# A change to a kernel

A Trainium2 kernel in raw Bass. Each change is traced through the code before it is run; then its result is given, and at the end why.

## The inputs

From the reference program:

~~~python
D_MODEL = 1024
BATCH = 1
SEQ = 512
DEPTH = 1
HEAD_DIM = 64
SB_HEADS = 8
SA_HEADS = 8
SA_KV_HEADS = 2
IDX_HEADS = 8
IDX_DIM = 32
TOPK_MAX = 256
Q_BLOCK = 128
D_FF = 4 * D_MODEL
EPS = 1e-6
SB_W = SB_HEADS * HEAD_DIM
SA_QW = SA_HEADS * HEAD_DIM
SA_KVW = SA_KV_HEADS * HEAD_DIM
IDX_QW = IDX_HEADS * IDX_DIM
SPLIT_SIZES = (SB_W, SB_W, SB_W, SA_QW, SA_KVW, SA_KVW, IDX_QW, IDX_DIM, IDX_HEADS, D_MODEL, D_MODEL)
PROJ_W = SB_W * 3 + SA_QW + 2 * SA_KVW + IDX_QW + IDX_DIM + IDX_HEADS + 2 * D_MODEL
kernel_name = "hybrid_stickbreak_dsa_gated_block"
_drawn_inputs = setup_inputs
def setup_inputs(seed: int = 0) -> dict:
    key = jax.random.key(seed)
    ks = jax.random.split(key, 16)
    L = DEPTH
    def nrm(k, shape, fan_in):
        return jax.random.normal(k, shape, jnp.float32) * (fan_in ** -0.5)
    def gain(k, shape):
        return 1.0 + 0.02 * jax.random.normal(k, shape, jnp.float32)
    return {
        "x": jax.random.normal(ks[0], (BATCH, SEQ, D_MODEL), jnp.float32),
        "norm_mix": gain(ks[1], (L, D_MODEL)),
        "w_in": nrm(ks[2], (L, D_MODEL, PROJ_W), D_MODEL),
        "q_norm_sb": gain(ks[3], (L, HEAD_DIM)),
        "k_norm_sb": gain(ks[4], (L, HEAD_DIM)),
        "q_norm_sa": gain(ks[5], (L, HEAD_DIM)),
        "k_norm_sa": gain(ks[6], (L, HEAD_DIM)),
        "w_branch_sb": nrm(ks[7], (L, SB_W, D_MODEL), SB_W),
        "w_branch_sa": nrm(ks[8], (L, SA_QW, D_MODEL), SA_QW),
        "w_out": nrm(ks[9], (L, D_MODEL, D_MODEL), D_MODEL),
        "norm_mlp": gain(ks[10], (L, D_MODEL)),
        "w_ff1": nrm(ks[11], (L, D_MODEL, D_FF), D_MODEL),
        "w_ff2": nrm(ks[12], (L, D_FF, D_MODEL), D_FF),
    }
def setup_inputs(seed=0):
    import zlib
    import numpy as np
    out = dict(_drawn_inputs(seed))
    spreads = {}
    factors = {'q_norm_sb': 8.0, 'k_norm_sb': 8.0, 'q_norm_sa': 8.0, 'k_norm_sa': 8.0, 'norm_mlp': 3.367}
    for name, (base, spread) in spreads.items():
        noise = np.random.default_rng([zlib.crc32(name.encode()), seed]).standard_normal(out[name].shape)
        drawn = base * np.exp(spread * noise) if base else spread * noise
        out[name] = __import__('jax').numpy.asarray(drawn.astype(out[name].dtype))
    for name, factor in factors.items():
        out[name] = (out[name] * factor).astype(out[name].dtype)
    return out
~~~

## The kernel

This version passes the check below. Parts that the changes do not touch are left out, as marked.

~~~python
from contextlib import ExitStack
import concourse.bass as bass
from concourse import mybir
ALU = mybir.AluOpType
ACT = mybir.ActivationFunctionType
AX = mybir.AxisListType
F32 = mybir.dt.float32
F32R = mybir.dt.float32r
I32 = mybir.dt.int32
BF16 = mybir.dt.bfloat16
P = 128
S = 512
D = 1024
FF = 4 * D
TB = S // P
KD = D // P
HD = 64
# ... lines 18 to 20 left out
IXH, IXD = 8, 32
# ... lines 22 to 28 left out
RAW, CUT, SLAB = 4, 2, 2048
GROUPS = [C_KVI, C_QSB, C_KSB, C_QSA, C_VSB]
KVI, QSB, KSB, QSA, VSB = range(5)
SL_PROJ = 0
SL_GATE = SL_PROJ + 2 * len(GROUPS)
SL_BR = SL_GATE + 8
SL_OUT = SL_BR + 4
SL_FF = SL_OUT + 4
FG = 8
# ... lines 38 to 46 stand in the diff
    with ctx:
        def sb(name, shape, dt, where=ctx):
            return where.enter_context(nc.sbuf_tensor(name, shape, dt))
        def sem(name):
            return ctx.enter_context(nc.semaphore(name))
# ... lines 52 to 57 left out
        sp_hi = sb("sp_hi", [P, ZW], F32R, early)
        sp_lo = sb("sp_lo", [P, ZW], F32R, early)
# ... lines 60 to 62 left out
        b_hi = sb("b_hi", [P, KD, S], F32R, late)
        b_lo = sb("b_lo", [P, KD, S], F32R, late)
        cut3_hi = sb("cut3_hi", [P, SLAB], F32R, late)
        cut3_lo = sb("cut3_lo", [P, SLAB], F32R, late)
        late.close()
        sb("under_attention_and_mlp", [P, 24, S], F32)
        cut_hi = sb("cut_hi", [P, CUT, SLAB], F32R)
        cut_lo = sb("cut_lo", [P, CUT, SLAB], F32R)
        a_hi = sb("a_hi", [P, KD, S], F32R)
        a_lo = sb("a_lo", [P, KD, S], F32R)
        raw = sb("raw", [P, RAW, SLAB], F32)
# ... lines 74 to 96 left out
        cold_b = sb("cold_b", [P, S], BF16)
# ... lines 98 to 112 left out
        def slot(j, n=1):
            return gates[:, j:j + n, :].rearrange("p a b -> p (a b)")
        x_tok = gates[:, 0:8, :].rearrange("p (m a) b -> p m (a b)", m=TB)
        xres = x_tok
        SQ = 8
        xn2 = [slot(8, 2), slot(10, 2)]
# ... lines 119 to 124 left out
        left_hi, left_lo = (t[:, 0:7, :].rearrange("p q (j t) -> p q j t", j=2) for t in (a_hi, a_lo))
        raw_f, raw_w = [raw[:, (SL_FF + j) % RAW, :] for j in (0, 1)], [raw[:, (SL_FF + j) % RAW, :] for j in (2, 3)]
# ... lines 127 to 130 left out
        t3, t4 = pair(slot(10, 2)), t2
        right = {A11: b11, S2: t2, A12: b21, S1: t1, S4: b22, S3: t3, A22: t4}
        zsum = [slot(8), slot(9)]
        home3 = [(pair(cut3_hi[:, a:a + 1024]), pair(cut3_lo[:, a:a + 1024])) for a in (0, 1024)] + [
            (pair(home_hi[:, :]), pair(home_lo[:, :]))]
        home4 = [(pair(cut_hi[:, s, a:a + 1024]), pair(cut_lo[:, s, a:a + 1024])) for s in range(2) for a in (0, 1024)]
        home = [home3[j] for j in (1, 2, 0, 1, 2, 0, 2)]
        last_right = [b11, b21, b12, b22]
        home_last = [home4[0], home4[1], home3[1], home3[0]]
        tok = [slot(0), slot(1)]
        kw_sb = slot(6)
        lg_flat = lg[:, :, :].rearrange("p a b -> p (a b)")
        q_parts = [t[:, 0:2 * S].rearrange("p (a b) -> p a b", a=2) for t in (sp_hi, sp_lo)]
        k_parts = [slot(3).bitcast(F32R), slot(4).bitcast(F32R)]
        q_in, k_in = gates[:, 8:16, :], slot(5)
        kw_raw = lg[:, 0, 0:320].rearrange("p (k c) -> p k c", k=KD)
        mix_row = lg[0:1, 1, 0:D]
# ... lines 148 to 154 stand in the diff
        weights = [gates[:, a:a + 3, :].rearrange("p a b -> p (a b)")[:, 0:ZW] for a in (8, 11)]
        sa_s = [lg_flat[:, j * S:(j + 1) * S] for j in range(4)]
        sa_bias = [qo_sb[:, 2 * j + 1, :] for j in range(4)]
        pT = [kv_sb[:, j].rearrange("p a b -> p (a b)").rearrange("p (g i r t) -> p g i r t", g=SAKV, i=4, r=2)
              for j in range(2)]
        ps = ctx.enter_context(nc.psum_tensor("ps", [P, 8 * S], F32))
        def bank(j, a=0, b=S):
            return ps[:, j * S + a:j * S + b]
        x_in = [sem(f"x_in{j}") for j in range(TB)]
        x2_in = [sem(f"x2_in{j}") for j in range(TB)]
        mix_row_in = sem("mix_row_in")
# ... lines 166 to 170 left out
        half_hi = sem("half_hi")
        half_cut = sem("half_cut")
        kw_in = sem("kw_in")
        raw_in = [sem(f"raw_in{j}") for j in range(RAW)]
        hi_done = sem("hi_done")
        lo_done = sem("lo_done")
# ... lines 177 to 196 left out
        sq_done = sem("sq_done")
        ss_done = sem("ss_done")
        hr_done = sem("hr_done")
        proj_out = sem("proj_out")
# ... lines 201 to 206 stand in the diff
        ix_ready = sem("ix_ready")
        wT_done = sem("wT_done")
        w_ready = sem("w_ready")
        rel_done = sem("rel_done")
# ... lines 211 to 262 left out
        last_done = sem("last_done")
        x_final = sem("x_final")
        y_out = sem("y_out")
        def rows(w, r0, nk, c0, nc_):
            return w[r0:r0 + nk * P, c0:c0 + nc_].rearrange("(k p) c -> p k c", p=P)
        x_d = x[0]
        win, wsb, wsa, wout, wf1, wf2 = w_in[0], w_branch_sb[0], w_branch_sa[0], w_out[0], w_ff1[0], w_ff2[0]
        def slab_source(i):
# ... lines 271 to 275 left out
            if i < SL_OUT:
                q = i - SL_BR
                c0 = 512 * (q // 2)
# ... lines 279 to 305 left out
        def cut_slot(i, part, k, nk):
            w = SLAB // nk
            return part[:, i % CUT, k * w:(k + 1) * w]
        def act_cut(i, part=0, parts=1):
# ... lines 310 to 315 left out
            if part == parts - 1:
                cut.then_inc(hi_done, 1)
        def dve_cut(i, part=0, parts=1):
            nc.vector.wait_ge(hi_done, i + 1)
            w = SLAB // parts
            cut = nc.vector.tensor_tensor(cut_slot(i, cut_lo, part, parts), raw[:, i % RAW, part * w:(part + 1) * w],
                                          cut_slot(i, cut_hi, part, parts).bitcast(F32), ALU.subtract)
            if part == parts - 1:
                cut.then_inc(lo_done, 1)
        def stationary_weights(i, k, nk, col, dst, rhs_hi, rhs_lo, start, stop):
            w_hi = cut_slot(i, cut_hi, k, nk)[:, col:col + P]
            w_lo = cut_slot(i, cut_lo, k, nk)[:, col:col + P]
            nc.tensor.matmul(dst, w_hi, rhs_hi, start=start, stop=False)
            nc.tensor.matmul(dst, w_hi, rhs_lo, start=False, stop=False)
            return nc.tensor.matmul(dst, w_lo, rhs_hi, start=False, stop=stop)
        def moving_weights(i, k, dst, l_hi, l_lo, start, stop):
            w_hi, w_lo = cut_slot(i, cut_hi, k, 4), cut_slot(i, cut_lo, k, 4)
            nc.tensor.matmul(dst, l_hi, w_hi, start=start, stop=False)
            nc.tensor.matmul(dst, l_hi, w_lo, start=False, stop=False)
            return nc.tensor.matmul(dst, l_lo, w_hi, start=False, stop=stop)
# ... lines 336 to 339 left out
        def sa_head(n):
            r, g = divmod(n % 8, SAKV)
            return GQ * g + r
        block = ctx.enter_context(nc.Block())
        @block.sync
        def _(sp):
            def load(i):
                if i >= RAW:
                    sp.wait_ge(lo_done, i - RAW + 1)
# ... lines 349 to 363 stand in the diff
                sp.dma_start(x_tok[:, m, :], x_d[m * P:(m + 1) * P, :]).then_inc(x_in[m], 16)
            for j, g in enumerate((q_norm_sb, k_norm_sb, q_norm_sa, k_norm_sa)):
                sp.dma_start(gain_rows[j:j + 1, :].rearrange("o (a b) -> o a b", b=HD),
                             g.unsqueeze(1).to_broadcast([1, 2, HD])).then_inc(gains_in, 16)
            sp.dma_start(kw_raw, rows(win, 0, 8, C_KW, 40)).then_inc(kw_in, 16)
            for i in range(2, 6):
                load(i)
            sp.wait_ge(kix_out, 1)
            for quad in range(4):
                p = slice(IXD * quad, IXD * quad + IXD)
                sp.dma_start(k_in[p, :], k_parts[quad % 2][0:IXD, :].bitcast(F32)).then_inc(ix_stacked, 16)
            sp.wait_ge(tr_out, 4)
            for quad in range(4):
                p = slice(IXD * quad, IXD * quad + IXD)
                for h in range(4):
                    sp.dma_start(q_in[p, h::4, :],
                                 q_parts[quad // 2][IXD * h:IXD * h + IXD, :, :].bitcast(F32)).then_inc(ix_stacked, 16)
            for i in range(6, SL_OUT + 4):
                load(i)
            for m in range(TB):
                sp.wait_ge(mg_cut, 4 * (m // 2) + 4)
                if m == 2:
                    sp.dma_start(mlp_gain, norm_mlp.to_broadcast([P, D])).then_inc(mlp_gain_in, 16)
                sp.dma_start(xres[:, m, :], x_d[m * P:(m + 1) * P, :]).then_inc(x2_in[m], 16)
            def load_f(n, half):
                j = (SL_FF + half) % RAW
                sp.dma_start(raw[:, j, :].rearrange("p (k c) -> p k c", k=8),
                             wf1[:, bass.ds(512 * n + 256 * half, 256)].rearrange("(k p) c -> p k c", p=P)
                             ).then_inc(raw_in[j], 16)
            def load_w(n, half):
                j = (SL_FF + 2 + half) % RAW
                sp.dma_start(raw[:, j, :].rearrange("p (j c) -> p j c", j=2),
                             wf2[bass.ds(512 * n, 512), :].rearrange("(j h p) c -> h p j c", h=2, p=P)[half]
                             ).then_inc(raw_in[j], 16)
            for half in range(2):
                sp.wait_ge(lo_done, SL_FF - RAW + half + 1)
                load_f(0, half)
            for half in range(2):
                sp.wait_ge(lo_done, SL_FF - 2 + half + 1)
                load_w(0, half)
            sp.wait_ge(f_lo, 1)
            load_f(1, 0)
            sp.wait_ge(f_lo, 2)
            load_f(1, 1)
            def load_round(g, f0=True, rest=True):
                if f0:
                    sp.wait_ge(f_lo, 2 * g + 3)
                    load_f(g + 2, 0)
                if rest:
                    sp.wait_ge(r_lo, 7 * g + 1)
                    load_w(g + 1, 0)
                    if f0:
                        sp.wait_ge(f_lo, 2 * g + 4)
                        load_f(g + 2, 1)
                    sp.wait_ge(r_lo, 7 * g + 5)
                    load_w(g + 1, 1)
            load_round(0)
# ... lines 421 to 432 stand in the diff
            def link(ins):
                count[0] += 1
                ins.then_inc(pool_self, 1)
                pool.wait_ge(pool_self, count[0])
            pool.memset(minus_half[:, :], -0.5)
            pool.memset(one_row, 1.0).then_inc(one_row_made, 1)
            link(pool.memset(ident[:, :], 0.0))
# ... lines 440 to 443 left out
            link(pool.memset(const_f[:, 2, :], 0.0))
# ... lines 445 to 447 left out
                               pattern=[[1, P]], channel_multiplier=-1).then_inc(const_made, 1)
            def rows_rsqrt(m):
                pool.wait_ge(row_sq, m + 1)
                link(pool.tensor_scalar(row_ms[:, m:m + 1], row_ss[:, m:m + 1], 1.0 / D, EPS, ALU.mult, ALU.add))
# ... lines 452 to 457 stand in the diff
                nh = 2 if g == KVI else 8
                for m in range(TB):
                    if g == KSB and m != 2:
# ... lines 461 to 467 left out
                    link(pool.tensor_scalar(head_ms[:, j, 0:nh], head_ss[:, j, 0:nh], 1.0 / HD, EPS, ALU.mult, ALU.add))
# ... lines 469 to 471 left out
                if g == QSB:
                    link(pool.iota(dist_i, pattern=[[-1, S]], base=S - P, channel_multiplier=1))
                    pool.tensor_copy(dist[:, :], dist_i).then_inc(dist_done, 1)
                    link(pool.memset(topmask[0], 0.0))
# ... lines 476 to 479 left out
            for n in range(32):
# ... lines 481 to 484 left out
                if n % 8 == 0:
# ... lines 486 to 488 left out
                    pool.tensor_tensor(bias, bias, topmask[b], ALU.add).then_inc(bias_done, 1)
# ... lines 490 to 493 left out
            for f in range(8):
                pool.wait_ge(br_out, 8 * (f // 4) + 4 + f % 4 + 1)
                pool.tensor_tensor(gates[:, f, :], gates[:, f, :], gates[:, 8 + f, :], ALU.add).then_inc(mg_sum, 1)
            for m in range(TB):
                rows_rsqrt(TB + m)
            def left_low(g, q):
                pool.wait_ge(l_hi, 7 * g + HI.index(q) + 1)
                return pool.tensor_tensor(left_lo[:, q], left[q], left_hi[:, q].bitcast(F32), ALU.subtract).then_inc(l_lo, 1)
            def left_parts(g, first=False):
# ... lines 503 to 506 left out
                pool.tensor_tensor(sum_of[S1], h21, h22, ALU.add).then_inc(s_made, 1)
                left_low(g, A11)
                pool.wait_ge(s_made, 4 * g + 1)
                pool.tensor_tensor(sum_of[S2], sum_of[S1], h11, ALU.subtract).then_inc(s_made, 1)
                left_low(g, S2)
                pool.tensor_tensor(sum_of[S3], h11, h21, ALU.subtract).then_inc(s_made, 1)
                pool.wait_ge(s_made, 4 * g + 2)
                pool.tensor_tensor(sum_of[S4], h12, sum_of[S2], ALU.subtract).then_inc(s_made, 1)
# ... lines 515 to 519 left out
            for c in range(4):
                pool.wait_ge(hid_hi, c + 1)
                pool.tensor_tensor(left_lo[:, c], pair(hid[:, c, :]), left_hi[:, c].bitcast(F32), ALU.subtract).then_inc(hid_lo, 1)
        @block.scalar
        def _(act):
            A = nc.scalar.activation
            def norm_square(m, src, junk):
                A(junk, src, ACT.Square, accum_out=row_ss[:, m:m + 1]).then_inc(row_sq, 1)
            def norm_hi(u, dst):
                m, hf = divmod(u % 8, 2)
                act.wait_ge(nt_done, u + 1)
                A(dst[:, 4 * hf:4 * hf + 4, m * P:(m + 1) * P],
                  bank(4 + u % 2).rearrange("p (a b) -> p a b", a=4), ACT.Copy).then_inc(nt_hi, 1)
# ... lines 533 to 538 stand in the diff
                if m >= 1:
                    act.wait_ge(row_sq, m)
# ... lines 541 to 551 stand in the diff
                else:
                    norm_hi(2 * m - 2, a_hi)
                    norm_hi(2 * m - 1, a_hi)
            norm_hi(6, a_hi)
            norm_hi(7, a_hi)
            act.wait_ge(gain_t, 1)
            A(gain[:, :], bank(7, 0, 4), ACT.Copy).then_inc(gain_ready, 1)
            act.wait_ge(gain_ready, 1)
            for j in (0, 2):
                A(gain[:, j:j + 1], gain[:, j:j + 1], ACT.Copy, scale=HD ** -0.5).then_inc(gain_ready, 1)
            act.wait_ge(kw_in, 16)
            A(kw_hi, kw_raw, ACT.Copy).then_inc(kw_hi_done, 1)
            def square(n):
                g, m = divmod(n, TB)
# ... lines 566 to 568 left out
                w = P if g == KVI else S
                A(slot(2)[:, 0:w], bank(m, 0, w), ACT.Square).then_inc(sq_done, 1)
            def turned(n):
                g, m = divmod(n, TB)
                act.wait_ge(tr_done, n + 1)
                b, t = 4 + n % 2, slice(m * P, (m + 1) * P)
                if g == KVI:
                    A(k_sa[:, t], bank(b, 0, P), ACT.Copy, scale=gain[:, 3:4])
                    A(q_parts[0][:, :, t], bank(b, P, 3 * P).rearrange("p (a b) -> p a b", a=2),
                      ACT.Copy).then_inc(qix_hi, 1)
                else:
                    dst, gj = {QSB: (q_sb, 0), KSB: (kT_sb, 1), QSA: (qT_sa, 2)}[g]
                    A(dst[:, :, t], bank(b).rearrange("p (a b) -> p a b", a=4), ACT.Copy,
                      scale=gain[:, gj:gj + 1]).then_inc(tr_out, 1)
            def index_start():
                act.wait_ge(wT_done, 1)
                A(w_tok[:, :, :], bank(7, 0, TB * IXH).rearrange("p (a b) -> p a b", a=TB), ACT.Copy,
                  scale=IXH ** -0.5).then_inc(w_ready, 1)
                act.wait_ge(ix_stacked, 20 * 16)
                A(q_stack[:, 0:4, :], q_in[:, 0:4, :], ACT.Copy).then_inc(ix_ready, 1)
            def index_relus(part, cut=None):
                for u in range(4 * part, 4 * part + 4):
# ... lines 591 to 594 left out
                    A(rel[u % 2][:, 0:w], bank(6 + u % 2, 0, w), ACT.Relu, scale=IXD ** -0.5).then_inc(relu_done, 1)
                    if cut is not None:
                        act_cut(cut, u % 4, 4)
            for g in range(5):
                if g == KVI:
# ... lines 600 to 608 left out
                if g != KSB:
                    act_cut(2 * g + 2)
                if g < 4:
                    for m in range(3 if g == KVI else 0, TB):
# ... lines 613 to 618 stand in the diff
                    act_cut(2 * g + 3)
            def zset(h):
                return ps[:, 3 * (h % 2) * S:3 * (h % 2) * S + ZW]
            def decay(h):
# ... lines 623 to 626 left out
                A(buf, zset(h), ACT.Abs).then_inc(act_self, 1)
                act.wait_ge(act_self, 2 * h + 1)
                A(buf, buf, ACT.Exp, scale=-1.0).then_inc(act_self, 1)
            def log_of_decay(h):
                buf = lg[:, h % 2, :]
                act.wait_ge(act_self, 2 * h + 2)
                A(buf, buf, ACT.Ln, bias=1.0).then_inc(ln_done, 1)
            def gate_out(f):
                act.wait_ge(gate_done, f + 1)
                A(gates[:, f, :], bank(gate_bank(f)), ACT.Exp, scale=-1.0).then_inc(gate_exp, 1)
            glns = [0]
            def gate_sigmoid(f):
                act.wait_ge(gate_exp, f + 1)
                A(gates[:, f, :], gates[:, f, :], ACT.Ln, bias=1.0).then_inc(gate_ln, 1)
                glns[0] += 1
                act.wait_ge(gate_ln, glns[0])
                A(gates[:, f, :], gates[:, f, :], ACT.Exp, scale=-1.0).then_inc(gsb_ready if f < 8 else gsa_ready, 1)
            for c in range(SBH // 2):
# ... lines 645 to 657 left out
                for h in (2 * c, 2 * c + 1):
                    act.wait_ge(tri_done, h + 1)
                    A(weights[h % 2], zset(h), ACT.Exp).then_inc(a_done, 1)
                gate_out(2 * c + 1)
            for n in range(32 + 2):
# ... lines 663 to 667 left out
                if n >= 2:
# ... lines 669 to 675 left out
                    A(pT[u % 2][:, q % 2, 0:b + 1, q % 4 // 2, :],
                      bank(2 + q % 2, 0, (b + 1) * P).rearrange("p (a b) -> p a b", b=P), ACT.Copy).then_inc(pt_out, 1)
# ... lines 678 to 688 left out
            for c in range(8):
                if c == 4:
                    act.wait_ge(osa_out, 8)
                A(b_hi[:, c, :], (oT_sb if c < 4 else qT_sa)[:, c % 4, :], ACT.Copy).then_inc(o_hi, 1)
# ... lines 693 to 695 left out
            for q in range(4):
                if q < 4:
                    act_cut(SL_BR + 2 + q)
                if q % 2:
                    for j in range(4):
                        f = 4 * (q // 2) + j
                        act.wait_ge(mg_sum, f + 1)
                        A(a_hi[:, f, :], gates[:, f, :], ACT.Copy).then_inc(mg_hi, 1)
            act_cut(SL_OUT + 2)
            act_cut(SL_OUT + 3)
            def f_high(n, half):
                act.wait_ge(*ff_arrived(half, n))
                A(ff_slab(n, half)[0], raw_f[half], ACT.Copy).then_inc(f_hi, 1)
# ... lines 709 to 723 left out
            def relu(n, c, first=False):
# ... lines 725 to 728 left out
                A(hid[:, c, :], ff1_bank(c, first), ACT.Relu).then_inc(f1_relu, 1)
            def left_high(n, q, first=False):
# ... lines 731 to 736 left out
                A(left_hi[:, q], left[q], ACT.Copy).then_inc(l_hi, 1)
# ... lines 738 to 740 left out
            def right_high(g, q, first=False):
# ... lines 742 to 750 left out
                A(home[q][0], right[q], ACT.Copy).then_inc(r_hi, 1)
            def hidden_high(c):
                act.wait_ge(f1_sq, 4 * (FG - 1) + c + 1)
                act.wait_ge(prod_done, prod_end(FG - 2, c))
                A(left_hi[:, c], pair(hid[:, c, :]), ACT.Copy).then_inc(hid_hi, 1)
            def last_high(u):
# ... lines 757 to 761 left out
                A(home_last[u][0], last_right[u], ACT.Copy).then_inc(last_hi, 1)
# ... lines 763 to 813 left out
        def _(dve):
            count = [0]
            def link(ins):
                count[0] += 1
                ins.then_inc(dve_self, 1)
                dve.wait_ge(dve_self, count[0])
# ... lines 820 to 826 stand in the diff
            def norm_scale(m, dst, src, g):
                dve.wait_ge(row_ready, m + 1)
                V.scalar_tensor_tensor(out=dst, in0=src, scalar=row_r[:, m:m + 1], in1=g,
                                       op0=ALU.mult, op1=ALU.mult).then_inc(row_scaled, 1)
            def norm_lo(u, hi, lo):
                m, hf = divmod(u % 8, 2)
                at = (slice(None), slice(4 * hf, 4 * hf + 4), slice(m * P, (m + 1) * P))
                dve.wait_ge(nt_hi, u + 1)
                V.tensor_tensor(lo[at], bank(4 + u % 2).rearrange("p (a b) -> p a b", a=4), hi[at].bitcast(F32),
                                ALU.subtract).then_inc(nt_cut, 1)
            def dve_half(i):
                dve.wait_ge(half_hi, i + 1)
                V.tensor_tensor(cut_slot(i, cut_lo, 0, 2), raw[:, i, 0:SLAB // 2], cut_slot(i, cut_hi, 0, 2).bitcast(F32),
                                ALU.subtract).then_inc(half_cut, 1)
            mix_gain = ps[:, 6 * S:8 * S]
            dve.wait_ge(mix_spread, 1)
            norm_scale(0, x_tok[:, 0, :], x_tok[:, 0, :], mix_gain)
            dve_half(0)
# ... lines 845 to 857 stand in the diff
            V.tensor_tensor(kw_lo, kw_raw, kw_hi.bitcast(F32), ALU.subtract).then_inc(kw_cut, 1)
            def topk_steps():
                for b in range(1, TB):
                    dve.wait_ge(causal_done, b)
                    for r in range(TOPK // 8):
                        link(V.max(best8[:, :], topmask[b]))
                        link(V.match_replace(out=topmask[b], in_to_replace=best8[:, :], in_values=topmask[b],
# ... lines 865 to 872 left out
            def head_sums(n):
                g, m = divmod(n, TB)
                nh = 2 if g == KVI else 8
# ... lines 876 to 878 left out
                V.tensor_reduce(head_ss[:, n % 2, 0:nh], slot(2)[:, 0:nh * HD].rearrange("p (h d) -> p h d", d=HD),
                                AX.X, ALU.add).then_inc(ss_done, 1)
            def head_scaled(n):
                g, m = divmod(n, TB)
                nh = 2 if g == KVI else 8
# ... lines 884 to 899 left out
            def index_scores(part, cut=None):
                for u in range(4 * part, 4 * part + 4):
                    b, h = u // 8 + 1, u % 8
                    dve.wait_ge(relu_done, u + 1)
                    src, wgt = rel[u % 2][:, 0:(b + 1) * P], w_tok[:, b, h:h + 1]
                    if h == 0:
                        V.tensor_scalar(topmask[b], src, wgt, None, ALU.mult).then_inc(score_done, 1)
                    else:
                        dve.wait_ge(score_done, u)
                        V.scalar_tensor_tensor(out=topmask[b], in0=src, scalar=wgt, in1=topmask[b],
                                               op0=ALU.mult, op1=ALU.add).then_inc(score_done, 1)
                    if cut is not None:
                        dve_cut(cut, u % 4, 4)
            for g in range(5):
                if g == KVI:
# ... lines 915 to 919 left out
                if g == QSB:
                    for m in range(TB):
                        dve.wait_ge(qix_hi, m + 1)
                        t = slice(m * P, (m + 1) * P)
                        V.tensor_tensor(q_parts[1][:, :, t], bank(4 + m % 2, P, 3 * P).rearrange("p (a b) -> p a b", a=2),
                                        q_parts[0][:, :, t].bitcast(F32), ALU.subtract).then_inc(tr_out, 1)
                        if m == 1:
                            dve_cut(2 * KVI + 3)
                if g == KSB:
                    dve.wait_ge(w_ready, 1)
                    index_scores(0, 2 * QSB + 3)
                    index_scores(1)
                if g != KSB:
# ... lines 933 to 943 stand in the diff
                            if m < 3:
                                head_sums(4 * g + m)
                            if m in (1, 2):
                                head_scaled(4 * g + m - 1)
                    for m in range(2 if g in (KVI, KSB) else 0, TB):
# ... lines 949 to 962 left out
                if g in (KSB, QSA):
                    dve_cut(2 * g + 3)
# ... lines 965 to 968 left out
            def softplus(h):
                buf = lg[:, h % 2, :]
                dve.wait_ge(ln_done, h + 1)
                link(V.scalar_tensor_tensor(out=buf, in0=zset(h), scalar=0.0, in1=buf, op0=ALU.max, op1=ALU.add))
            def softplus_cut(h):
# ... lines 974 to 977 left out
                V.tensor_tensor(sp_lo[:, :], buf, sp_hi[:, :].bitcast(F32), ALU.subtract).then_inc(sp_done, 1)
# ... lines 979 to 1025 left out
            for c in range(8):
                dve.wait_ge(o_hi, c + 1)
                V.tensor_tensor(b_lo[:, c, :], (oT_sb if c < 4 else qT_sa)[:, c % 4, :],
                                b_hi[:, c, :].bitcast(F32), ALU.subtract).then_inc(o_cut, 1)
            dve_cut(SL_BR + 1)
            for q in range(4):
# ... lines 1032 to 1037 left out
                if q % 2:
                    for j in range(4):
                        f = 4 * (q // 2) + j
                        dve.wait_ge(mg_hi, f + 1)
                        V.tensor_tensor(a_lo[:, f, :], gates[:, f, :], a_hi[:, f, :].bitcast(F32),
                                        ALU.subtract).then_inc(mg_cut, 1)
            def add_to_x(n, m):
                part = xres[:, m, n * 512:(n + 1) * 512]
# ... lines 1046 to 1052 left out
            def f_low(n, half):
                dve.wait_ge(f_hi, 2 * n + half + 1)
                hi, lo = ff_slab(n, half)
                V.tensor_tensor(lo, raw_f[half], hi.bitcast(F32), ALU.subtract).then_inc(f_lo, 1)
# ... lines 1057 to 1085 left out
            def right_low(g, q):
                dve.wait_ge(r_hi, 7 * g + q + 1)
                hi, lo = home[q]
                V.tensor_tensor(lo, right[q], hi.bitcast(F32), ALU.subtract).then_inc(r_lo, 1)
            def t1_t3(g, first=False):
# ... lines 1091 to 1094 left out
                V.tensor_tensor(t1, b12, b11, ALU.subtract).then_inc(t_made, 1)
                dve.wait_ge(*ff_arrived(3, g))
                V.tensor_tensor(t3, b22, b12, ALU.subtract).then_inc(t_made, 1)
            def t2_made(g, first=False):
# ... lines 1099 to 1101 left out
                V.tensor_tensor(t2, b22, t1, ALU.subtract).then_inc(t_made, 1)
            def t4_made(g):
                dve.wait_ge(t_made, 4 * g + 3)
                dve.wait_ge(r_lo, 7 * g + 2)
                V.tensor_tensor(t4, b21, t2, ALU.subtract).then_inc(t_made, 1)
            BANK = {A11: 0, A12: 0, S2: 2, S3: 2, A22: 2, S1: 4, S4: 4}
            PART = {A12: (0, 0), S1: (2, 1), S4: (0, 1), S3: (2, 1), A22: (2, 0)}
            WROTE = {A11: (-1, S2), S2: (0, A11), A12: (-1, A12), S1: (-1, S3), S4: (-1, S4), S3: (0, S1), A22: (-1, A22)}
            def drain(g, q, first=False, last=False):
                back, wrote = WROTE[q]
                for t in range(2):
# ... lines 1113 to 1117 left out
                    src = bank(BANK[q] + t)
                    if q in (A11, S2):
                        if first and q == A11:
                            add = V.tensor_copy(zsum[t], src)
                        else:
                            add = V.tensor_tensor(zsum[t], src, zsum[t], ALU.add)
                    else:
                        m, n = PART[q]
                        part = xres[:, m + t, n * 512:(n + 1) * 512]
                        add = V.tensor_tensor(part, src, part, ALU.add)
                    add.then_inc(drained, 1)
            def add_z(m, n, drains):
                for t in range(2):
                    dve.wait_ge(drained, drains + t + 1)
                    part = xres[:, m + t, n * 512:(n + 1) * 512]
                    V.tensor_tensor(part, part, zsum[t], ALU.add).then_inc(z_added, 1)
# ... lines 1134 to 1166 left out
            def last_low(u):
                dve.wait_ge(last_hi, u + 1)
                hi, lo = home_last[u]
                V.tensor_tensor(lo, last_right[u], hi.bitcast(F32), ALU.subtract).then_inc(last_lo, 1)
            def dve_last_end(g):
# ... lines 1172 to 1177 left out
                drain(g, S3)
                add_z(0, 1, 14 * g + 2 * S4)
                last_low(3)
                add_z(2, 1, 14 * g + 2 * S3)
# ... lines 1182 to 1194 stand in the diff
            with dve.Fori(1, FG - 2) as g:
                dve_round(g)
                dve_round_end(g)
            dve_round(FG - 2)
            dve_last_end(FG - 2)
        @block.tensor
        def _(pe):
            T = nc.tensor
            def norm_turn(m, src):
                pe.wait_ge(row_scaled, m + 1)
                for hf in range(2):
                    u = 2 * m + hf
                    if u >= 2:
                        pe.wait_ge(nt_cut, u - 1)
                    for k in range(4):
                        t = T.transpose(bank(4 + u % 2, k * P, (k + 1) * P),
                                        src[:, (4 * hf + k) * P:(4 * hf + k + 1) * P], ident[:, :])
                    t.then_inc(nt_done, 1)
            def keep_warm(n):
                for _ in range(n):
                    T.matmul(bank(3), ident_b, cold_b[:, :], start=True, stop=True)
            pe.wait_ge(one_row_made, 1)
            pe.wait_ge(mix_row_in, 16)
            for hf in range(2):
                mm = T.matmul(bank(6 + hf), one_row, mix_row[:, hf * S:(hf + 1) * S], start=True, stop=True)
            mm.then_inc(mix_spread, 1)
            pe.wait_ge(const_cut, 1)
            keep_warm(WARM[0])
            pe.wait_ge(ident_done, 1)
            def slab_ready(i):
                pe.wait_ge(lo_done, i + 1)
            def project_part(g, half, m, between=None, first=False):
# ... lines 1227 to 1237 stand in the diff
                    if between is not None:
                        between(k)
                return mm
            def project(g, half, index=False):
                slab_ready(SL_PROJ + 2 * g + half)
                for m in range(3 if g == VSB and half else TB):
# ... lines 1244 to 1251 left out
                    mm = project_part(g, half, m, (lambda k: index_logits(u0 + k)) if index and u0 >= 0 else None)
                    if half == 1:
                        mm.then_inc(proj_done, 1)
                    elif m == TB - 1:
                        mm.then_inc(half_done, 1)
                    if half == 0:
                        turn(4 * (g - 1) + m)
            def turn(n):
                g, m = divmod(n, TB)
# ... lines 1261 to 1263 left out
                for k in range(3 if g == KVI else 4):
                    t = T.transpose(bank(4 + n % 2, k * P, (k + 1) * P), tok[n % 2][:, k * P:(k + 1) * P], ident[:, :])
                t.then_inc(tr_done, 1)
            norm_turn(0, x_tok[:, 0, :])
            keep_warm(WARM[1])
            project_part(KVI, 0, 0, first=True)
            project_part(KVI, 1, 0, first=True).then_inc(proj_done, 1)
            for m in range(1, TB):
                pe.wait_ge(nt_cut, 2 * m + 2)
                project_part(KVI, 0, m)
                if m == 1:
                    norm_turn(2, x_tok[:, 2, :])
                project_part(KVI, 1, m).then_inc(proj_done, 1)
                if m == 1:
                    norm_turn(3, x_tok[:, 3, :])
                if m == 2:
                    pe.wait_ge(gains_in, 64)
# ... lines 1281 to 1289 stand in the diff
                for m in range(TB):
                    t = T.transpose(bank(7, m * IXH, (m + 1) * IXH), kw_sb[32:40, m * P:(m + 1) * P], ident[32:40, 32:40])
                t.then_inc(wT_done, 1)
            def index_logits(u):
# ... lines 1294 to 1296 left out
                T.matmul(bank(6 + u % 2, 0, (b + 1) * P), q_stack[:, h, b * P:(b + 1) * P],
# ... lines 1298 to 1307 left out
            def logits(c):
                if c:
                    pe.wait_ge(a_done, 2 * c)
                for i in range(4):
                    for h in (2 * c, 2 * c + 1):
                        p = slice(64 * (h % 2), 64 * (h % 2) + 64)
                        T.matmul(zt(h, i), kT_sb[p, c, i * P:(i + 1) * P], q_sb[p, c, i * P:S],
                                 start=(i != 3), stop=False, skip_group_check=True)
                for h in (2 * c, 2 * c + 1):
                    for i in range(4):
                        mm = T.matmul(zt(h, i)[:, 0:P], ident_b, mask_b, start=False, stop=False, skip_group_check=True)
                    mm.then_inc(z_done, 1)
            def sum_later(h):
                pe.wait_ge(sp_done, h + 1)
                for i in range(4):
                    for j in range(i, 4):
                        a = ZCOL[j]
                        if j == 3:
                            mm = T.matmul(zt(h, i, j), tri_f if i == j else ones_f, lg[:, h % 2, a:a + P],
                                          start=False, stop=True, skip_group_check=True)
                            continue
                        for part in (sp_hi, sp_lo):
                            mm = T.matmul(zt(h, i, j), tri_r if i == j else ones_r, part[:, a:a + (4 - j) * P],
                                          start=False, stop=False, skip_group_check=True)
                mm.then_inc(tri_done, 1)
            def weighted_values(c):
# ... lines 1334 to 1338 left out
                for i in range(4):
                    for h in (2 * c, 2 * c + 1):
                        p0 = 64 * (h % 2)
                        mm = T.matmul(bank(6, i * P, S)[p0:p0 + 64, :], v_sb[:, i, h * HD:(h + 1) * HD],
                                      weights[h % 2][:, ZCOL[i]:ZCOL[i] + (4 - i) * P], start=(i == 0), stop=(i == 3),
                                      skip_group_check=True)
                mm.then_inc(av_done, 1)
            def gate(f, k0=0, k1=KD):
# ... lines 1347 to 1357 left out
                for k in range(k0, k1):
                    mm = stationary_weights(i, k, KD, (f % 2) * P, bank(gate_bank(f)), a_hi[:, k, :], a_lo[:, k, :],
                                            start=(k == 0), stop=(k == KD - 1))
                if k1 == KD:
                    mm.then_inc(gate_done, 1)
# ... lines 1363 to 1399 left out
            def sa_values(u):
# ... lines 1401 to 1404 left out
                for i in range(b + 1):
                    for g in range(SAKV):
                        mm = T.matmul(bank(4 + u % 2, 0, 2 * P)[64 * g:64 * g + 64, :], v_sa[:, i, 64 * g:64 * g + 64],
                                      pT[u % 2][:, g, i], start=(i == 0), stop=(i == b))
                mm.then_inc(pv_done, 1)
# ... lines 1410 to 1426 left out
            for q in range(4):
                i = SL_BR + q
                slab_ready(i)
                for j in range(4):
# ... lines 1431 to 1434 left out
                    for k in range(4):
# ... lines 1436 to 1438 left out
                        mm = stationary_weights(i, k, 4, j * P, bank(4 * (q % 2) + j), b_hi[:, c, :], b_lo[:, c, :],
                                                start=(k == 0), stop=(k == 3))
                    mm.then_inc(br_done, 1)
            def out_part(n, half, m):
                for k in range(4):
# ... lines 1444 to 1446 left out
                    mm = moving_weights(SL_OUT + 2 * n + half, k, bank(m), a_hi[:, kk, t], a_lo[:, kk, t],
# ... lines 1448 to 1451 left out
            for m in range(TB):
                mm = out_part(0, 0, m)
            mm.then_inc(half_done, 1)
# ... lines 1455 to 1468 left out
            def ff1_part(n, c, a, b, into=None):
                w_hi, w_lo = ff_slab(n, c // 2)
                dst = bank(6 + c % 2 if into is None else into, a, b)
                for k in range(KD):
# ... lines 1473 to 1475 left out
                    mm = T.matmul(dst, w_lo[:, w], b_hi[:, k, a:b], start=False, stop=(k == KD - 1))
# ... lines 1477 to 1482 left out
            BANK = {A11: 0, A12: 0, S2: 2, S3: 2, A22: 2, S1: 4, S4: 4}
            BEFORE = {A11: (-1, A12), S2: (-1, A22), S1: (-1, S4), A12: (0, A11), S4: (0, S1), S3: (0, S2), A22: (0, S3)}
            def product(g, q, first=False):
                hi, lo = home[q]
# ... lines 1487 to 1490 left out
                for t in range(2):
                    if not (first and back):
                        pe.wait_ge(drained, 14 * (g + back) + 2 * before + t + 1)
                    for j in range(2):
                        l_h, l_l = (part[:, q, j, t * P:(t + 1) * P] for part in (left_hi, left_lo))
                        dst = bank(BANK[q] + t)
                        T.matmul(dst, l_h, hi[:, j, :], start=opens and j == 0, stop=False, skip_group_check=True)
                        T.matmul(dst, l_h, lo[:, j, :], start=False, stop=False, skip_group_check=True)
                        mm = T.matmul(dst, l_l, hi[:, j, :], start=False, stop=(j == 1), skip_group_check=True)
                    mm.then_inc(prod_done, 1)
# ... lines 1501 to 1504 left out
            norm_turn(TB + 3, xn2[1])
# ... lines 1506 to 1524 left out
                ff1(g + 1, 3)
                product(g, A22, first)
            pe_round(0, first=True)
# ... lines 1528 to 1536 stand in the diff
                    pe.wait_ge(drained, held + 2 * {0: A12, 2: A22, 4: S4}[LAST_BANK[u] // 2 * 2] + u % 2 + 1)
                for c in range(4):
                    if u == 0:
                        pe.wait_ge(hid_lo, c + 1)
# ... lines 1541 to 1547 stand in the diff
                mm.then_inc(last_done, 1)
_INS = ["x", "norm_mix", "w_in", "q_norm_sb", "k_norm_sb", "q_norm_sa", "k_norm_sa",
        "w_branch_sb", "w_branch_sa", "w_out", "norm_mlp", "w_ff1", "w_ff2"]
_OUTS = [((1, S, D), "float32")]
def kernel(**inputs):
# ... lines 1553 to 1562 left out
    for i, (shape, dtype) in enumerate(_OUTS):
# ... lines 1564 to 1569 left out
~~~

## The check

Each version is built for the chip and then run in the instruction-level simulator with its race detector on. The run must end, and the outputs must be finite and agree with the reference within bounds. A version can fail by a data race, a semaphore race, a deadlock, NaN or inf, wrong values, a read of memory that it has not written, or a refusal by the build. The simulator fills memory that was never written with NaN and refuses most reads of bytes that still belong to an earlier tile.

## Change 1, to the kernel above

~~~diff
--- before.py
+++ after.py
@@ -38,9 +38,10 @@
 A11, S2, A12, S1, S4, S3, A22 = range(7)
 HI = [A11, A12, S1, S2, S3, S4, A22]
 LAST_BANK = [0, 1, 4, 5, 6, 7, 2, 3]
+OUT_PARTS = [(u % TB, 512 * (u // TB), 512 * (u // TB) + 512) for u in range(7)] + [(3, 512, 768), (3, 768, 1024)]
 ZCOL = [0, 512, 1024, 896]
 ZW = 1280
-WARM = (2, 7)
+WARM = (4, 3)
 def block_kernel(nc, x, norm_mix, w_in, q_norm_sb, k_norm_sb, q_norm_sa, k_norm_sa,
                  w_branch_sb, w_branch_sa, w_out, norm_mlp, w_ff1, w_ff2, out):
     ctx = ExitStack()
@@ -148,7 +149,9 @@
         gain_rows = lg[0:4, 0, 384:512]
         one_row = dist[0:1, 0:P]
         mlp_gain = slot(12, 2)
-        kw_hi, kw_lo = (t[:, 0:320].rearrange("p (k c) -> p k c", k=KD) for t in (sp_hi, sp_lo))
+        kw_both = sp_hi[:, 0:104 * KD].rearrange("p (k c) -> p k c", k=KD)
+        kw_hi, kw_gap, kw_lo = kw_both[:, :, 0:40], kw_both[:, :, 40:64], kw_both[:, :, 64:104]
+        kw_low = slot(7)
         rel = [lg_flat[:, j * S:(j + 1) * S] for j in range(2)]
         MOFF = [0, 128, 384, 768]
         topmask = [topm[:, MOFF[b]:MOFF[b] + (b + 1) * P] for b in range(TB)]
@@ -201,6 +204,7 @@
         tr_done = sem("tr_done")
         tr_out = sem("tr_out")
         kix_done = sem("kix_done")
+        kix_low = sem("kix_low")
         kix_out = sem("kix_out")
         qix_hi = sem("qix_hi")
         ix_stacked = sem("ix_stacked")
@@ -349,15 +353,14 @@
                 for p0, np_, nk, src in slab_source(i):
                     dst = raw[p0:p0 + np_, i % RAW, :].rearrange("p (k c) -> p k c", k=nk)
                     sp.dma_start(dst, src).then_inc(raw_in[i % RAW], 16)
-            sp.dma_start(mix_row, norm_mix).then_inc(mix_row_in, 16)
             sp.dma_start(x_tok[:, 0, :], x_d[0:P, :]).then_inc(x_in[0], 16)
             def load_half(i, hf):
                 dst = raw[:, i, :].rearrange("p (k c) -> p k c", k=4)
                 sp.dma_start(dst[:, 2 * hf:2 * hf + 2, :], rows(win, 512 * i + 256 * hf, 2, GROUPS[KVI], 512)
                              ).then_inc(raw_in[i] if hf else half_in[i], 16)
             load_half(0, 0)
+            sp.dma_start(x_tok[:, 1, :], x_d[P:2 * P, :]).then_inc(x_in[1], 16)
             load_half(0, 1)
-            sp.dma_start(x_tok[:, 1, :], x_d[P:2 * P, :]).then_inc(x_in[1], 16)
             load_half(1, 0)
             load_half(1, 1)
             for m in range(2, TB):
@@ -421,12 +424,10 @@
             with sp.Fori(1, FG - 2) as g:
                 load_round(g)
             load_round(FG - 2, f0=False)
-            for u in range(8):
-                n, m = divmod(u, TB)
-                sp.wait_ge(x_final, u + 1)
-                sp.dma_start(out[0, m * P:(m + 1) * P, n * 512:(n + 1) * 512],
-                             xres[:, m, n * 512:(n + 1) * 512]).then_inc(y_out, 16)
-            sp.wait_ge(y_out, 16 * 8)
+            for v, (m, c0, c1) in enumerate(OUT_PARTS):
+                sp.wait_ge(x_final, v + 1)
+                sp.dma_start(out[0, m * P:(m + 1) * P, c0:c1], xres[:, m, c0:c1]).then_inc(y_out, 16)
+            sp.wait_ge(y_out, 16 * len(OUT_PARTS))
         @block.gpsimd
         def _(pool):
             count = [0]
@@ -452,6 +453,11 @@
                 pool.tensor_tensor(row_r[:, m:m + 1], row_ms[:, m:m + 1], minus_half[:, 0:1],
                                    ALU.pow).then_inc(row_ready, 1)
             for m in range(TB):
+                if m == 2:
+                    pool.wait_ge(hi_done, 2)
+                    pool.wait_ge(lo_done, 1)
+                    pool.tensor_tensor(cut_slot(1, cut_lo, 1, 2), raw[:, 1, SLAB // 2:SLAB],
+                                       cut_slot(1, cut_hi, 1, 2).bitcast(F32), ALU.subtract).then_inc(lo_done, 1)
                 rows_rsqrt(m)
             n_norm = 0
             for g in range(4):
@@ -533,6 +539,7 @@
             def act_half(i):
                 act.wait_ge(half_in[i], 16)
                 A(cut_slot(i, cut_hi, 0, 2), raw[:, i, 0:SLAB // 2], ACT.Copy).then_inc(half_hi, 1)
+            act.dma_start(mix_row, norm_mix).then_inc(mix_row_in, 16)
             nc.scalar.preload_act_table_set("natural_log_exp_and_others")
             for m in range(TB):
                 act.wait_ge(x_in[m], 16)
@@ -541,11 +548,11 @@
                 norm_square(m, x_tok[:, m, :], slot(SQ, 2))
                 if m == 0:
                     act_half(0)
+                elif m == 1:
                     norm_hi(0, a_hi)
-                    norm_hi(1, a_hi)
                     act.wait_ge(raw_in[0], 16)
                     act_cut(0, 1, 2)
-                elif m == 1:
+                    norm_hi(1, a_hi)
                     act_half(1)
                     act.wait_ge(raw_in[1], 16)
                     act_cut(1, 1, 2)
@@ -613,6 +620,9 @@
                         if g == KSB:
                             index_relus(2 + m, 2 * g + 2 if m == 1 else None)
                         square(4 * g + m)
+                if g == KVI:
+                    act.wait_ge(kix_done, 1)
+                    A(kw_low[0:40, :], bank(6)[64:104, :], ACT.Copy).then_inc(kix_low, 1)
                 if g == QSB:
                     index_start()
                 if g < VSB:
@@ -820,7 +830,8 @@
             V = nc.vector
             dve.wait_ge(ident_done, 1)
             dve.wait_ge(const_made, 1)
-            V.memset(cold_b[:, :], 0.0)
+            link(V.memset(cold_b[:, :], 0.0))
+            V.tensor_copy(kw_gap, cold_b[:, 0:24 * KD].rearrange("p (k c) -> p k c", k=KD))
             V.tensor_copy(const_r[:, :, :], const_f[:, 0:2, :])
             V.tensor_copy(ident_b, ident[:, :])
             V.tensor_copy(mask_b, mask_f).then_inc(const_cut, 1)
@@ -845,13 +856,12 @@
             norm_lo(0, a_hi, a_lo)
             dve_cut(0, 1, 2)
             norm_lo(1, a_hi, a_lo)
+            norm_scale(1, x_tok[:, 1, :], x_tok[:, 1, :], mix_gain)
             dve_half(1)
-            norm_scale(1, x_tok[:, 1, :], x_tok[:, 1, :], mix_gain)
-            dve_cut(1, 1, 2)
             for m in range(2, TB):
-                norm_scale(m, x_tok[:, m, :], x_tok[:, m, :], mix_gain)
                 norm_lo(2 * m - 2, a_hi, a_lo)
                 norm_lo(2 * m - 1, a_hi, a_lo)
+                norm_scale(m, x_tok[:, m, :], x_tok[:, m, :], mix_gain)
             norm_lo(6, a_hi, a_lo)
             norm_lo(7, a_hi, a_lo)
             dve.wait_ge(kw_hi_done, 1)
@@ -933,11 +943,11 @@
                     dve_cut(2 * g + 2)
                 if g < 4:
                     if g == KVI:
-                        dve.wait_ge(kix_done, 1)
-                        link(V.tensor_copy(k_parts[0][0:IXD, :], bank(6)[0:IXD, :]))
-                        V.tensor_tensor(k_parts[1][0:IXD, :], bank(6)[0:IXD, :], k_parts[0][0:IXD, :].bitcast(F32),
-                                        ALU.subtract)
-                        V.tensor_copy(kw_sb[32:40, :], bank(6)[32:40, :]).then_inc(kix_out, 1)
+                        dve.wait_ge(kix_low, 1)
+                        link(V.tensor_tensor(kw_sb[0:40, :], bank(6)[0:40, :], kw_low[0:40, :], ALU.add))
+                        link(V.tensor_copy(k_parts[0][0:IXD, :], kw_sb[0:IXD, :]))
+                        V.tensor_tensor(k_parts[1][0:IXD, :], kw_sb[0:IXD, :], k_parts[0][0:IXD, :].bitcast(F32),
+                                        ALU.subtract).then_inc(kix_out, 1)
                     if g == KSB:
                         for m in range(TB):
                             index_scores(2 + m, 2 * g + 2 if m == 2 else None)
@@ -1182,13 +1192,13 @@
                 add_z(2, 0, 14 * g + 2 * S3)
                 square(g + 1, 3)
                 drain(g, A22, last=True)
-                for u in range(8):
-                    n, m = divmod(u, TB)
-                    part = xres[:, m, n * 512:(n + 1) * 512]
-                    dve.wait_ge(last_done, u + 1)
+                for v, (m, c0, c1) in enumerate(OUT_PARTS):
+                    part = xres[:, m, c0:c1]
+                    src = bank(LAST_BANK[min(v, 7)], c0 % 512, c0 % 512 + c1 - c0)
+                    dve.wait_ge(last_done, v + 1)
                     dve.wait_ge(drained, 14 * g + 14)
                     dve.wait_ge(z_added, 6)
-                    V.tensor_tensor(part, bank(LAST_BANK[u]), part, ALU.add).then_inc(x_final, 1)
+                    V.tensor_tensor(part, src, part, ALU.add).then_inc(x_final, 1)
             dve.wait_ge(wo_out, 8)
             dve_round(0, first=True)
             dve_round_end(0, first=True)
@@ -1227,11 +1237,11 @@
                 for k in range(4):
                     kk, t = 4 * half + k, slice(m * P, (m + 1) * P)
                     if first and k == 0:
+                        if half:
+                            norm_turn(1, x_tok[:, 1, :])
                         pe.wait_ge(half_cut, half + 1)
                         pe.wait_ge(nt_cut, half + 1)
                     if first and k == 2:
-                        if half:
-                            norm_turn(1, x_tok[:, 1, :])
                         slab_ready(half)
                     mm = moving_weights(SL_PROJ + 2 * g + half, k, bank(proj_bank(g, m)), a_hi[:, kk, t], a_lo[:, kk, t],
                                         start=(kk == 0), stop=(kk == 7))
@@ -1281,9 +1291,10 @@
                     T.transpose(bank(7, 0, 4), gain_rows[:, :], ident[0:4, 0:4]).then_inc(gain_t, 1)
             pe.wait_ge(kw_cut, 1)
             for k in range(KD):
-                T.matmul(bank(6)[0:40, :], kw_hi[:, k, :], a_hi[:, k, :], start=(k == 0), stop=False)
-                T.matmul(bank(6)[0:40, :], kw_hi[:, k, :], a_lo[:, k, :], start=False, stop=False)
-                mm = T.matmul(bank(6)[0:40, :], kw_lo[:, k, :], a_hi[:, k, :], start=False, stop=(k == KD - 1))
+                T.matmul(bank(6)[0:104, :], kw_both[:, k, :], a_hi[:, k, :], start=(k == 0), stop=(k == KD - 1),
+                         skip_group_check=True)
+                mm = T.matmul(bank(6)[0:40, :], kw_hi[:, k, :], a_lo[:, k, :], start=False, stop=(k == KD - 1),
+                              skip_group_check=True)
             mm.then_inc(kix_done, 1)
             def index_weights():
                 pe.wait_ge(kix_out, 1)
@@ -1528,9 +1539,10 @@
             with pe.Fori(1, FG - 1) as g:
                 pe_round(g)
             held = 14 * (FG - 2)
-            for u in range(8):
-                n, m = divmod(u, TB)
-                dst = bank(LAST_BANK[u])
+            for v, (m, c0, c1) in enumerate(OUT_PARTS):
+                u, n = min(v, 7), c0 // 512
+                a, b = c0 % 512, c0 % 512 + c1 - c0
+                dst = bank(LAST_BANK[u], a, b)
                 if u in (4, 5):
                     pe.wait_ge(f1_sq, 4 * (FG - 1) + u - 1)
                 else:
@@ -1541,7 +1553,7 @@
                     if c < 2:
                         pe.wait_ge(last_lo, 2 * n + c + 1)
                     l_h, l_l = (part[:, c, m // 2, m % 2 * P:m % 2 * P + P] for part in (left_hi, left_lo))
-                    hi, lo = (w[:, c // 2, :] for w in home_last[2 * n + c % 2])
+                    hi, lo = (w[:, c // 2, a:b] for w in home_last[2 * n + c % 2])
                     T.matmul(dst, l_h, hi, start=(c == 0), stop=False)
                     T.matmul(dst, l_h, lo, start=False, stop=False)
                     mm = T.matmul(dst, l_l, hi, start=False, stop=(c == 3))
~~~

### Trace

1. Hunks, in order.
- Constants: `OUT_PARTS` has nine entries, (m, c0, c1); `WARM` is (4, 3).
- `kw_both` is 832 columns of `sp_hi`, holding `kw_hi`, `kw_gap` and `kw_lo`; `kw_low` is `slot(7)`.
- New semaphore `kix_low`.
- SP: `mix_row` leaves; the second x tile loads earlier; output goes out in nine stores.
- Pool: at m == 2 it cuts the second half of slab 1 and increments `lo_done`.
- ACT: issues the `mix_row` DMA; reorders `norm_hi` and the cuts; copies bank 6 rows 64:104 to `kw_low`.
- DVE: `cold_b` memset linked, `kw_gap` zeroed; `dve_cut(1, 1, 2)` removed, `norm_scale` moved; index key is summed from bank 6 and `kw_low`; nine final adds.
- PE: `norm_turn(1)` earlier; kw product with 104 columns; nine final products, the last two in bank 3.

2. Sizes of `OUT_PARTS`. Entries 0..6 give m = 0,1,2,3,0,1,2 with columns 0:512 four times, then 512:1024 three times; entries 7 and 8 are (3,512,768) and (3,768,1024). All eight 512-column tiles are covered once. `sp.wait_ge(y_out, 16 * len(OUT_PARTS))` is 144, matched by nine stores of 16. Operand widths agree: 256 in `src`, `part` and `w[:, c // 2, a:b]`.

3. `mix_row` DMA on ACT. It writes `lg[0:1, 1, 0:1024]`, and PE waits `mix_row_in` 16 before its matmuls. One increment of 16 and one wait; the ACT queue may issue a plain DMA. Closed.

4. kw layout. 104 × 8 = 832 ≤ 1280. Gap source: 24 × 8 = 192 columns of `cold_b`, zeroed by the linked memset, so the copy reads finished bytes. `kw_lo` and the gap are DVE writes, the gap before `const_cut`, `kw_lo` with `kw_cut`; PE waits both. Does `turned` overwrite `sp_hi` through `q_parts[0]` too early? It waits `tr_done`, whose transposes PE issues after the kw matmuls, and the Trainium skill's TensorE page says matmuls complete in program order. Closed by `act.wait_ge(tr_done, n + 1)`.

5. Bank 6 sums. At k = 0 the M = 104 product has `start=True`, clearing the bits on four quadrants of bank 6. The M = 40 product then adds kw_hi·a_lo on rows 0:40. Rows 64:104 gather kw_lo·a_hi. The three former terms are all present after the add. The add takes one PSUM input and one SBUF input, legal on DVE. ACT reads 40 partitions from 64 and writes from 0; both starts are quadrant starts. `kix_low` orders ACT before DVE, and `kix_out` comes from the last instruction, after linked writes of `kw_sb` and `k_parts[0]`.

6. `kw_low` in `slot(7)`: these bytes were `x_tok[:, 3, 512:1024]`, last read by PE in `norm_turn(3)`, before `kix_done`. Any further use of slot 7 in left-out lines is not shown.

7. Can ACT's new wait close a cycle? ACT reaches it after `square(3)`, while DVE waits `kix_low` before its loop from m = 2. `slot(2)` is one buffer, so `square(3)` plausibly needs `head_sums(2)`. The DVE lines for KVI are left out; the printed KSB branch, whose later loop also starts at 2, does `head_sums` for m < 3 beforehand. That matches squares 0..2 being done early, so no cycle is shown.

8. Start-up progress. PE: `norm_turn(0)`, first product (half_cut 1, nt_cut 1, lo_done 1), then `norm_turn(1)` with row_scaled 2 and nt_cut 1, 2. DVE gives nt_cut 1, lo_done 1, nt_cut 2, row_scaled 2, half_cut 2. ACT m == 1 gives nt_hi 1, hi_done 1, nt_hi 2, half_hi 2, hi_done 2. Pool then makes lo_done 2 and row_ready 3. Middle trip: DVE at m = 2 needs nt_hi 3, 4, from `norm_turn(1)`. Last: `norm_scale(3)` gives row_scaled 4 for `norm_turn(3)`. No cycle. The gain transpose into bank 7 follows `norm_turn(3)`, hence the last read of `mix_gain`.

9. `lo_done` from two engines. DVE makes 1, Pool waits 1 and makes 2. DVE makes 3 in `dve_cut(2)`, after hi_done 3; ACT reaches that cut after `norm_hi(7)`, which needs `norm_turn(3)`, which PE issues after `slab_ready(1)` passed. So the counts cannot swap.

10. What else did lo_done 2 promise? Before, `dve_cut(1, 1, 2)` made it on DVE, after `dve_half(1)` on the same FIFO queue. Who waits on 2? PE, which also waits `half_cut` 2, and SP: `load(5)` runs `sp.wait_ge(lo_done, i - RAW + 1)` = 2, then writes `raw[..., 5 % 4 = 1, :]`. `dve_half(1)` reads `raw[:, 1, 0:1024]`. Is that read now before lo_done 2?

11. Pool's causes for that increment are hi_done 2 and lo_done 1, with its own `rows_rsqrt(1)` behind it. hi_done 2 comes from ACT after `act_half(1)`, which has no wait on DVE's subtraction; its earlier `norm_hi(1)` needs only PE transposes. lo_done 1 comes from `dve_cut(0, 1, 2)`, after which DVE still runs `norm_lo(1)`, `norm_scale(1)` over 1024 columns and only then `dve_half(1)`. `half_cut` is waited on by PE alone. SP's way to `load(5)` has the waits of `load(4)` (lo_done 1) and this one; neither covers `dve_half(1)`. The DMA write of raw slot 1, first half, and the DVE read are therefore unordered. A late read would also give slab 1's low part from slab 5's data.

12. Last products. v = 7 and v = 8 both use `LAST_BANK[7]` = 3, columns 0:256 and 256:512. DVE, on last_done 8, reads bank 3 while PE goes on writing its other half: PE's only wait there is `drained`, already met. The Trainium skill's PSUM page says a TensorE write and a VectorE read in one bank and quadrant at once collide even on disjoint columns. That is a second unordered pair, met at the end of the run.

13. Weighing. The numerics and counts hold up. Two accesses lost or lack an order: the slab-5 load against `dve_half(1)`, early and visible to any order-based check, and the split bank 3. Both are of the data-race kind; the raw slot 1 pair is met first. The forecast is a data race.

Verdict before the run: it fails with a data race (chance of passing: 8 in 100).

### Result

The version failed with a data race.

~~~text
RaceCondition: Single-core race (core 0)
WRITE(raw) without proper synchronization with prior op READ(raw) which is DVE instruction #12, but this WRITE is only synchronized with DVE instructions through #9. The current op is SDMA packets on HWDGE queue of SP (qSPDynamicHW) engines 0,1,2,3,4,5,6,7,8,9,10,11,12,13,14,15 (#16 on engine 0).
Prior Instruction I-1556 : DVE TensorTensor wait:S[half_hi]>=2 out=[dt.float32r@cut_lo_set+2048:[[4096, 128], [1, 1024]]] in=[dt.float32@raw_set+2048:[[8192, 128], [1, 1024]], dt.float32@cut_hi_set+2048:[[4096, 128], [1, 1024]]] op=AluOpType.subtract  update:S[half_cut]++1
Current Instruction I-70 :  SP DMACopy wait:S[lo_done]>=2 out=[dt.float32@raw_set+2048:[[8192, 128], [512, 4], [1, 512]]] in=[dt.float32@in_w_in_dram_set+2380288:[[4648, 128], [594944, 4], [1, 512]]] queue=qSPDynamicHW mode=Copy oob_is_err=True cce_op=AluOpType.bypass single_packet=False ant_dge_precooked=True  update:S[raw_in1]+=16
~~~

## Trying a fix

Steps 10 and 11 found this: SP's I-70 passes `lo_done` 2, while DVE's I-1556, `dve_half(1)`, still reads raw slot 1 at +2048; Pool's increment never waited for `half_cut` 2. Step 12's pair, bank 3 written for v = 8 while v = 7 is read, is mended too.

~~~diff
--- before.py
+++ after.py
@@ -38,5 +38,5 @@
 A11, S2, A12, S1, S4, S3, A22 = range(7)
 HI = [A11, A12, S1, S2, S3, S4, A22]
-LAST_BANK = [0, 1, 4, 5, 6, 7, 2, 3]
+LAST_BANK = [0, 1, 4, 5, 6, 7, 2, 3, 0]
 OUT_PARTS = [(u % TB, 512 * (u // TB), 512 * (u // TB) + 512) for u in range(7)] + [(3, 512, 768), (3, 768, 1024)]
 ZCOL = [0, 512, 1024, 896]
@@ -457,4 +457,5 @@
                     pool.wait_ge(hi_done, 2)
                     pool.wait_ge(lo_done, 1)
+                    pool.wait_ge(half_cut, 2)
                     pool.tensor_tensor(cut_slot(1, cut_lo, 1, 2), raw[:, 1, SLAB // 2:SLAB],
                                        cut_slot(1, cut_hi, 1, 2).bitcast(F32), ALU.subtract).then_inc(lo_done, 1)
@@ -1195,5 +1196,5 @@
                 for v, (m, c0, c1) in enumerate(OUT_PARTS):
                     part = xres[:, m, c0:c1]
-                    src = bank(LAST_BANK[min(v, 7)], c0 % 512, c0 % 512 + c1 - c0)
+                    src = bank(LAST_BANK[v], c0 % 512, c0 % 512 + c1 - c0)
                     dve.wait_ge(last_done, v + 1)
                     dve.wait_ge(drained, 14 * g + 14)
@@ -1543,5 +1544,7 @@
                 u, n = min(v, 7), c0 // 512
                 a, b = c0 % 512, c0 % 512 + c1 - c0
-                dst = bank(LAST_BANK[u], a, b)
+                dst = bank(LAST_BANK[v], a, b)
+                if v == 8:
+                    pe.wait_ge(x_final, 1)
                 if u in (4, 5):
                     pe.wait_ge(f1_sq, 4 * (FG - 1) + u - 1)
~~~

`lo_done` 2 now follows `dve_half(1)`, so `load(5)` is ordered. That subtraction needs only `row_ready` 2, made before Pool's wait, and ACT's `half_hi` 2, so no cycle appears. The ninth product moves to bank 0 after `x_final` 1, which DVE makes from `last_done` 1. The remaining risk is a second fault in left-out lines, such as another use of slot 7 or an order that the moved increments upset. Chance of passing: 77 in 100.

The patched version passed the check.

The run confirms that both mends together pass the simulator; neither was tested alone, and the patched version was not run on a chip. The patch cures the race. It gives up the overlap of Pool's cut with `dve_half(1)`; a `half_cut` 2 wait in SP before `load(5)` would keep it. Besides the two counts that the forecast names, DVE's queue also waits `hi_done` 1 and `nt_hi` 2 first; ACT makes both before `half_hi` 2, so they add no cycle.

## Why change 1 failed

The rule that decides the case follows from the message and the code: here the DMA's write must be ordered, by its own wait or by an earlier one on its queue, after every compute engine's read of the old bytes it overwrites. Before the change `dve_cut(1, 1, 2)` made the second `lo_done` increment, later on the same DVE queue than `dve_half(1)`, so that count also said that the first-half read was over.

A chip could be harmed (not run): the Trainium skill's overview says engines run in parallel and synchronize only through semaphores, so a late read would subtract from slab 5's bytes.

The trace in hindsight. The forecast was right, by the true cause: steps 10 and 11 named both accesses, the wait value 2 and why nothing orders them.

Step 12 is false in "PE's only wait there is `drained`": for v = 8 the products with c = 0 and 1 also wait `last_lo` 3 and 4. Entry v = 4 has already waited for both, so they order nothing, and the finding on bank 3 stands. The message does not report it, and the patched version moved the ninth product to bank 0, so no run shows whether the check would have reported the split bank.

Step 7 rested on left-out DVE lines for KVI, and step 6 left later uses of slot 7 open. The failing result settles neither; the patched version, which keeps both pieces of code, ran to the end and passed.

To carry over. When half of a slab's cut moves to another engine together with the increment that frees the raw slot, check that the freeing count, or another wait ahead of the refill, still covers the reader of the other half, which queue order alone had covered before.
